# A change to a kernel

A Trainium2 kernel in Tile. Each change is traced through the code before it is run; then its result is given, and at the end why.

## The inputs

From the reference program:

~~~python
D_MODEL = 1024
BATCH = 1
SEQ = 512
DEPTH = 1
CHUNK = 64
N_META = 16
Q_BLOCK = 128
D_MIX = D_MODEL
FOX_HEADS = 8
FOX_HEAD_DIM = 64
FOX_WIDTH = FOX_HEADS * FOX_HEAD_DIM
HG_HEADS = 4
HG_EXPAND = 128
HG_HEAD_V = (D_MIX - FOX_WIDTH) // HG_HEADS
HG_K = HG_HEADS * HG_EXPAND
HG_V = HG_HEADS * HG_HEAD_V
D_FF = -(-8 * D_MODEL // (3 * 256)) * 256
EPS = 1e-6
MASK_VALUE = -1e30
LOG_F_MIN = -30.0
IN_SIZES = (FOX_WIDTH, FOX_WIDTH, FOX_WIDTH, FOX_HEADS, HG_K, HG_K, HG_V, HG_V)
IN_COLS = sum(IN_SIZES)
DEPTH_2 = 2
CONV_WIDTH = 3
D_CONV = D_MODEL
N_RET_HEADS = 4
RET_QK_DIM = 256
RET_V_DIM = 512
D_RET_QK = N_RET_HEADS * RET_QK_DIM
D_RET_V = N_RET_HEADS * RET_V_DIM
ROPE_BASE = 10000.0
RMS_EPS = 1e-6
GN_EPS = 1e-5
D_IN = 4 * D_CONV + 2 * D_RET_QK + 2 * D_RET_V + 2 * D_MODEL
_drawn_inputs = setup_inputs
def setup_inputs(seed=0):
    out = dict(first_inputs(seed))
    for name, value in second_inputs(seed + 1).items():
        if name != "x":
            out[name + "_2"] = value
    return out
def setup_inputs(seed=0):
    import zlib
    import numpy as np
    out = dict(_drawn_inputs(seed))
    spreads = {}
    factors = {'hgrn_norm_w': 2.788, 'conv_b_2': 3.374}
    for name, (base, spread) in spreads.items():
        noise = np.random.default_rng([zlib.crc32(name.encode()), seed]).standard_normal(out[name].shape)
        drawn = base * np.exp(spread * noise) if base else spread * noise
        out[name] = __import__('jax').numpy.asarray(drawn.astype(out[name].dtype))
    for name, factor in factors.items():
        out[name] = (out[name] * factor).astype(out[name].dtype)
    return out
~~~

## The kernel

This version passes the check below. Parts that the changes do not touch are left out, as marked.

~~~python
import numpy as np
import concourse.bass as bass
import concourse.tile as tile
import concourse.bacc as bacc
from concourse import mybir
from concourse.bass_utils import run_bass_kernel_spmd
F32 = mybir.dt.float32
F32R = mybir.dt.float32r
AF = mybir.ActivationFunctionType
ALU = mybir.AluOpType
AX = mybir.AxisListType
DRAM = bass.MemoryType.DRAM
PSUM = bass.MemoryType.PSUM
AHEAD = 60
FILLS = (0, 1, 2, 3, 4, 33, 34, 35)
LAG = 3
LAGO = 2
KEEP = 7
FIRST = 144
# ... lines 20 to 25 stand in the diff
NT = NM + NX
HB = NT // 2
KD = 8
GLOB = (0, 80, 208, 336, 464)
NROW = (80, 128, 128, 128, 64)
WIN = (0, 80, 208, 336, 400)
# ... lines 32 to 34 left out
ALL = ((0, HB), (HB, HB))
XT = ((NM, NX),)
XTH = ((NM, HB - NM), (HB, HB))
X0 = ((0, NX),)
X0H = ((0, HB - NM), (HB - NM, HB))
# ... lines 40 to 49 left out
class Builder:
# ... lines 51 to 54 left out
    def open_common(self, stack):
# ... lines 56 to 58 left out
        self.tp = stack.enter_context(tc.tile_pool(name="tp", bufs=1))
# ... lines 60 to 69 left out
    def ps(self):
        return self.pp.tile([P, 512], F32, name="ps", tag="ps")
    def start(self, gen):
        c = [gen, 0]
        self.chains.append(c)
        self.advance(c)
        return c
    def advance(self, c):
        c[1] = next(c[0], None)
        if c[1] is None:
            self.chains.remove(c)
    def tick(self):
        for c in list(self.chains):
            c[1] -= 1
            if c[1] <= 0:
                self.advance(c)
# ... lines 86 to 89 left out
    def v(self, name, i):
        a, n = VEC[name]
        if isinstance(i, slice):
            return self.vec[:, a + i.start : a + i.stop]
        return self.vec[:, a + i : a + i + 1]
    def wtile(self, name):
        return self.wp.tile([P, 1040], F32 if name == "raw" else F32R, name=f"w{name}", tag=f"w{name}", bufs=3)
    def unit(self, src, pool=None, place=None, ahead=AHEAD):
        nc = self.nc
        cols = src.shape[-1]
        raw = self.wtile("raw")[:, :cols]
        if place:
            hi, lo = (x[:, :cols] for x in place)
        elif pool:
            hi, lo = (pool.tile([P, 1024], F32R, name=f"w{n}", tag=f"w{n}", bufs=KEEP)[:, :cols] for n in ("hi", "lo"))
        else:
            hi, lo = (self.wtile(n)[:, :cols] for n in ("hi", "lo"))
        with self.tc.high_priority(offset=ahead):
            nc.sync.dma_start(raw, src)
            nc.scalar.activation(hi, raw, AF.Copy)
            nc.vector.tensor_tensor(lo, raw, hi.bitcast(F32), ALU.subtract)
        return hi, lo
    def loadr(self, dst, src):
        n = int(np.prod(dst.shape[1:]))
        t = self.wtile("raw")[:, :n]
        if len(dst.shape) == 3:
            t = t.rearrange("p (a b) -> p a b", a=dst.shape[1])
        self.nc.sync.dma_start(t, src)
        self.nc.scalar.activation(dst, t, AF.Copy)
    def split(self, hi, lo, src, eng=None):
        nc = self.nc
        nc.scalar.activation(hi, src, AF.Copy)
        (eng or nc.vector).tensor_tensor(lo, src, hi.bitcast(F32), ALU.subtract)
# ... lines 123 to 127 left out
    def proj(self, units, xs, a, n):
        ps = self.ps()[:, :n]
        todo = [(hi, lo, off + j * P, kt) for hi, lo, ks, off in units for j, kt in enumerate(ks)]
        for i, (hi, lo, co, kt) in enumerate(todo):
            if i and i % KD == 0:
                self.tick()
            self.mm3(
                ps,
                (hi[:, co : co + P], lo[:, co : co + P]),
                (xs[0][:, kt, a : a + n], xs[1][:, kt, a : a + n]),
                i == 0,
# ... lines 139 to 151 stand in the diff
        def split(names, src, hi, lo):
            nc.scalar.activation(hi, src, AF.Copy)
# ... lines 154 to 171 stand in the diff
    def operands(self, xs, half, n, pool, pace, homes):
        nc = self.nc
        more = {k: tuple(pool.tile([P, 4, n], F32R, name=f"{k}{s}") for s in "hl") for k in ("n5", "n6", "m7")}
        X = {
            "m1": tuple(x[:, 0:4, half[0]] for x in xs),
            "m2": tuple(x[:, 4:8, half[0]] for x in xs),
            "m3": tuple(x[:, 4:8, half[1]] for x in xs),
            "m4": tuple(x[:, 0:4, half[1]] for x in xs),
            **more,
        }
        x4 = []
        def whole(out, k, h):
            nc.vector.tensor_tensor(
                out, xs[0][:, k : k + 2, half[h]].bitcast(F32), xs[1][:, k : k + 2, half[h]].bitcast(F32), ALU.add
            )
        def chain():
            yield pace[0]
            for kt in (0, 2):
                t = pool.tile([P, 6 * HB], F32, name="st", tag="sh", bufs=2)
                b11, b12, b22 = (t[:, 2 * n * j : 2 * n * (j + 1)].rearrange("p (k n) -> p k n", k=2) for j in range(3))
                part = lambda name: (x[:, kt : kt + 2] for x in more[name])
                whole(b11, kt, 0)
                whole(b12, kt, 1)
                nc.vector.tensor_tensor(b22, b11, b12, ALU.subtract)
                self.split(*part("n5"), b22)
                yield pace[1]
                whole(b22, 4 + kt, 1)
                nc.vector.tensor_tensor(b12, b12, b22, ALU.subtract)
                self.split(*part("m7"), b12)
                yield pace[1]
                nc.vector.tensor_tensor(b11, b12, b11, ALU.subtract)
                self.split(*part("n6"), b11)
                whole(b22, 4 + kt, 0)
                x4.append(homes[kt // 2]()[:, : 2 * n].rearrange("p (k n) -> p k n", k=2))
                nc.vector.tensor_tensor(x4[-1], b11, b22, ALU.add)
                yield pace[1]
        def fourth():
            for kt in (0, 2):
                self.split(X["m4"][0][:, kt : kt + 2], X["m4"][1][:, kt : kt + 2], x4[kt // 2])
        return X, chain(), fourth
    def seven(self, units, X, n, pool, fourth=None):
        nc = self.nc
        late = None
        def prod(ps, w, x, first):
            for kt in range(4):
                wk = tuple(y[:, kt * P : kt * P + P] for y in w)
                xk = tuple(y[:, kt] for y in x)
                for i, (p, q) in enumerate(((0, 0), (0, 1), (1, 0))):
                    nc.tensor.matmul(
                        ps, wk[p], xk[q], start=first and kt == 0 and i == 0, stop=kt == 3 and i == 2, skip_group_check=True
                    )
        def keep(ps):
            t = pool.tile([P, HB], F32, name="keep", tag="keep", bufs=4)[:, :n]
            nc.scalar.activation(t, ps, AF.Copy)
            return t
        def last(a, c, u, w, sink, part):
            if part == 0:
                prod(a, w["s4"], X["m3"], False)
                sink(0, 1, a, None)
            else:
# ... lines 232 to 238 stand in the diff
            d = self.ps()[:, :n]
            prod(d, w["a12"], X["m2"], True)
            sink(0, 0, d, m1)
            if late:
                last(*late, 0)
            prod(a, w["s2"], X["n6"], False)
            u = keep(a)
            if late:
                last(*late, 1)
            c = self.ps()[:, :n]
            prod(c, w["s3"], X["m7"], True)
            prod(a, w["s1"], X["n5"], False)
            sink(1, 1, c, keep(a))
            late = a, c, u, w, sink
            if fourth:
                fourth()
                fourth = None
        last(*late, 0)
        last(*late, 1)
    def tokproj(self, xs, w0, us, n):
        ps = self.ps()[:, :n]
        for kt in range(KD):
            hi, lo = us[kt // 4]
            c = (kt % 4) * n
            self.mm3(
                ps,
                (xs[0][:, kt, w0 : w0 + P], xs[1][:, kt, w0 : w0 + P]),
                (hi[:, c : c + n], lo[:, c : c + n]),
# ... lines 267 to 271 left out
        ps = self.ps()[: x2.shape[2], :n]
# ... lines 273 to 280 left out
    def metaproj(self, us, n):
        nc = self.nc
        ps = self.tokproj2(self.xm, us, n)
        r = self.tp.tile([P, NX], F32, name="mp", tag="sq", bufs=2)[:NM, :n]
        nc.scalar.activation(r, ps[32 : 32 + NM], AF.Copy)
        nc.vector.tensor_tensor(r, ps[:NM], r, ALU.add)
        return r
    def sqacc(self, acc, src, a, n, first, eng=None, last=False):
        nc = self.nc
        dst = acc[:, a : a + n]
        if first:
            nc.scalar.activation(dst, src, AF.Square)
        else:
            sq = self.tp.tile([P, NX], F32, name="sq", tag="sq", bufs=2)[:, :n]
            nc.scalar.activation(sq, src, AF.Square)
            if last:
                return sq
            (eng or nc.vector).tensor_tensor(dst, dst, sq, ALU.add)
    def stat(self, acc, cols, scale, eps, sq=None):
# ... lines 300 to 302 left out
        m = max(n for _, n in cols)
        for j, (a, n) in enumerate(cols):
            nc.tensor.matmul(st[:n, j : j + 1], acc[:, a : a + n], self.ones, start=True, stop=sq is None)
            if sq is not None:
# ... lines 307 to 316 left out
    def spread(self, r2, cols):
        rb = self.ps()
        o = 0
        for j, (a, n) in enumerate(cols):
            self.nc.tensor.matmul(
                rb[:, o : o + n], r2[:n, j : j + 1].to_broadcast([n, P]), self.ident[:n, :n], start=True, stop=True
            )
            o += n
        return rb[:, :o]
    def normed(self, src, g, dst, a, n, rb):
        nc = self.nc
        if isinstance(g, str):
            g = self.v(g, slice(0, KD))
        for kt in range(KD):
            t = self.tp.tile([P, HB], F32, name="nt", tag="nt", bufs=3)[:, :n]
            nc.vector.scalar_tensor_tensor(t, src[:, kt, a : a + n], g[:, kt : kt + 1], rb, ALU.mult, ALU.mult)
            self.split(dst[0][:, kt, a : a + n], dst[1][:, kt, a : a + n], t, nc.gpsimd if kt % 3 else nc.vector)
    def norm_chain(self, acc, sq, src, g, dst, a, n, waits):
        yield waits[0]
        cols = self.cols(a, n)
        r = self.stat(acc, cols, 1.0 / 1024, 1e-6, sq)
        yield waits[1]
        self.normed(src, g, dst, a, n, self.spread(r, cols))
    def block1(self, stack):
# ... lines 341 to 344 left out
        with tc.tile_pool(name="b1", bufs=1) as b1:
            mixh = tuple(b1.tile([P, 4, NX], F32R, name=f"mixh{s}") for s in "hl")
            fq = b1.tile([P, 4, NX], F32, name="fq")
# ... lines 348 to 352 left out
            xs = tuple(xsp.tile([P, KD, NT], F32R, name=f"xs{s}") for s in "hl")
            us = {}
            for u, s in ((0, 0), (0, 1), (1, 0), (2, 0), (3, 0), (1, 1), (2, 1), (3, 1)):
                a, n = X0H[s]
                if u not in us:
                    us[u] = self.unit(d["w_out"][0, u])
# ... lines 359 to 368 left out
    def out_proj(self, us, u, f, m, h, a, n):
        ps = self.proj([(*us, range(4), f * 512)], m, a, n)
        hv = h[:, 2 * u + f, NM + a : NM + a + n]
        self.nc.vector.tensor_tensor(hv, ps, hv, ALU.add)
    def mixer(self, b1, h, acc, mixh, fq, fk, lf8):
# ... lines 374 to 377 left out
        xs = tuple(hx.tile([P, KD, NT], F32R, name=f"x{s}") for s in "hl")
# ... lines 379 to 392 left out
        with tc.tile_pool(name="lbp", bufs=1) as lp:
# ... lines 394 to 398 left out
            def split0(a, n, ks):
                for kt in ks:
                    x, g = h0[:, kt, a : a + n], self.v("norm_mix", kt)
                    hi, lo = (x_[:, kt, a : a + n] for x_ in xs)
                    nc.scalar.activation(hi, x, AF.Copy, scale=g)
                    nc.vector.scalar_tensor_tensor(lo, x, g, hi.bitcast(F32), ALU.mult, ALU.subtract)
            A, B = (0, FIRST), (FIRST, NT - FIRST)
            zero = self.wtile("hi")[:, :512]
# ... lines 407 to 410 left out
            for k in range(2):
                raw, hi, lo = (self.wtile(n)[:, :1024] for n in ("raw", "hi", "lo"))
# ... lines 413 to 487 left out
        us = ([], [])
# ... lines 489 to 523 left out
        fx = fxs.enter_context(tc.tile_pool(name="fx", bufs=1, side="right"))
        qk = self.fox_heads(fx)
        for _ in self.fox_head(0, qk[0], fq, fk, cc):
            pass
        Vs = tuple(fx.tile([P, 4, 512], F32R, name=f"fV{s}") for s in "hl")
        Ve = fx.tile([P, 512], F32, name="fVe")
        nc.scalar.activation(Ve, fV[:, 4], AF.Copy)
        for t in range(4):
            src = fV[:, t]
# ... lines 533 to 539 left out
        mix = tuple(mp.tile([P, 4, NX], F32R, name=f"mixf{s}") for s in "hl")
# ... lines 541 to 557 left out
        ps = self.tokproj(xs, WIN1[t], self.vus, 256) if t else self.metaproj(self.vus, 256)
# ... lines 559 to 571 left out
        ps = self.tokproj(xs, WIN1[t], us, 260) if t else self.metaproj(us, 260)
# ... lines 573 to 579 left out
    def hgrn_step(self, hc, hd, t, f, omf, V, qT, og, M, Mk, mask, mixh):
# ... lines 581 to 583 left out
            self.lf = tuple(hc.tile([P, 5, P], F32R, name=f"lf{s}", tag=f"lf{s}", bufs=1) for s in "hl")
# ... lines 585 to 618 left out
        if t > 0:
            A = hc.tile([P, 576], F32, name="A", tag="A", bufs=1)
# ... lines 621 to 700 left out
    def fox_heads(self, fx):
        res = []
        for e in range(2):
            sa, sb = (fx.tile([P, NX], F32R, name=f"s{n}{e}") for n in "ab")
# ... lines 705 to 708 left out
    def fox_head(self, hd, qk, fq, fk, cc):
        nc = self.nc
        sa, sb, ma, mb = qk
        own, oth = (slice(a, a + 64) for a in (hd % 2 * 64, 64 - hd % 2 * 64))
        q, k = fq[own, hd // 2], fk[own, hd // 2]
        first = hd == 0
        if not first:
# ... lines 716 to 718 left out
        nc.scalar.activation(sa[own], q, AF.Copy)
        (nc.vector if first else nc.gpsimd).tensor_tensor(sa[oth], q, sa[own].bitcast(F32), ALU.subtract)
        yield
        if first:
# ... lines 723 to 726 left out
        (nc.vector if first else nc.gpsimd).tensor_tensor(mb[own], k, ma[own].bitcast(F32), ALU.subtract)
        yield
        if first:
            nc.scalar.activation(sb[own], q, AF.Copy)
        else:
            nc.gpsimd.tensor_scalar(sb[own], sa[own].bitcast(F32), 1.0, 0.0, ALU.mult, ALU.add)
        nc.gpsimd.tensor_scalar(mb[oth], cc[oth].bitcast(F32), self.sel[oth, hd : hd + 1], 0.0, ALU.mult, ALU.add)
        yield
    def fox(self, qk, mix, fq, fk, fills, Vs, cc):
        tc, nc, d = self.tc, self.nc, self.d
        with tc.tile_pool(name="fh", bufs=1) as fh:
            self.kdp = fh
            PM = [fh.tile([P, NX], F32R, name=f"PM{e}") for e in range(2)]
# ... lines 740 to 742 left out
            for i in range(32 + LAG + LAGO):
                hd, t = divmod(i, 4)
                if i == 0 and i in FILLS:
                    next(fills)
                if i < 32:
                    if t == 0:
                        nxt = self.fox_head(hd + 1, qk[(hd + 1) % 2], fq, fk, cc) if hd < 7 else iter(())
                    if t == 0:
                        PT = [fh.tile([P, 3, NX], F32R, name=f"PT{s}", tag=f"PT{s}", bufs=2) for s in "hl"]
# ... lines 752 to 754 left out
                    next(nxt, None)
                if i in FILLS and i:
                    next(fills)
# ... lines 758 to 762 left out
                self.tick()
    def fox_scores(self, fh, t, qk):
        nc = self.nc
        sa, sb, ma, mb = qk
        xw = slice(t * P, t * P + P)
        ext = NM + (t + 1) * P
        pt = fh.tile([P, NT], F32, name="pt", tag="pt", bufs=LAG + 1)
        st = fh.tile([P, 8], F32, name="fst", tag="fst", bufs=6)
        segs = ((0, ext),) if t < 3 else ALL
        pss = []
        for j, (a, n) in enumerate(segs):
            ps = self.ps()[:, :n]
            ks = slice(a, a + n)
            diag = a + n == ext
            nc.tensor.matmul(ps, sa[:, xw], ma[:, ks], start=True, stop=False)
            nc.tensor.matmul(ps, sb[:, xw], mb[:, ks], start=False, stop=not diag)
            if diag:
                nc.tensor.matmul(ps[:, n - P :], self.idr, self.neg, start=False, stop=True)
            nc.vector.tensor_reduce(st[:, j : j + 1], ps, AX.X, ALU.max, negate=True)
# ... lines 782 to 784 left out
        for j, (a, n) in enumerate(segs):
# ... lines 786 to 791 left out
    def fox_turn(self, t, hd, PT, PM, meta, pt):
        nc = self.nc
        xw = slice(t * P, t * P + P)
        px = self.ps()
        for i in range(t + 1):
            a = NM + i * P
# ... lines 798 to 801 left out
        nc.tensor.transpose(pm[:NM, xw], pt[:, :NM], self.ident)
        k = min(t + 1, 3)
        src = px[:, : k * P].rearrange("p (i n) -> p i n", n=P)
        hi, lo = (x[:, :k, xw] for x in PT[:2])
        self.split(hi, lo, src)
        if t == 3:
            nc.scalar.activation(PT[2], px[:, 3 * P :], AF.Copy)
            self.split(PM[:NM], PM[32 : 32 + NM], pm[:NM])
    def fox_out(self, hd, PT, PM, mix, Vs):
        nc = self.nc
        hp = (hd % 2) * 64
        hr = slice(hp, hp + 64)
        po = self.ps()
        vc = slice(hd // 2 * P, hd // 2 * P + P)
        for j in range(2):
            nc.tensor.matmul(po, Vs[j][:, 0, vc], PM, start=j == 0, stop=False)
        for i in range(4):
            xw = slice(i * P, NX)
# ... lines 820 to 823 left out
        hi, lo = (x[hr, hd // 2] for x in mix)
        self.split(hi, lo, po[hr])
    def ffn(self, h, acc, xs, last_chain):
        tc, nc, d = self.tc, self.nc, self.d
        NF = 22
        NA = 8
        PLAIN = 4
        SPLIT = 4
        hn = NX // 2
        HALF = (slice(NM, NM + hn), slice(NM + hn, NT))
# ... lines 834 to 840 stand in the diff
            def act_out(i, g, up, c):
# ... lines 842 to 859 stand in the diff
                    c = slice(h * hn, h * hn + hn)
                    if j:
                        nc.vector.tensor_tensor(u[:, c], ps, other, ALU.subtract)
                        if h == 0:
                            act_out(i, g, u, slice(0, NX))
# ... lines 865 to 870 left out
            def pairs(i0, i1):
                for i in range(i0, i1):
                    yield d["w_gate"][i], d["w_up"][i], sink(i)
            def down(i, i0, i1):
                us = []
                for a in range(i0, i1, KD):
                    k = min(KD, i1 - a)
                    hi, lo = self.unit(d["w_down"][i, :, a * P : (a + k) * P])
                    us.append((hi, lo, range(a - i0, a - i0 + k), 0))
                return us
            def down_out(i, us, a, n):
                ps = self.proj(us, act, a, n)
                hv = h[:, i, NM + a : NM + a + n]
                nc.vector.tensor_tensor(hv, ps, hv, ALU.add)
# ... lines 885 to 903 stand in the diff
                down_out(i, down(i, 0, NA), *X0[0])
            self.seven(pairs(NA, NF), X, hn, ff)
            for i in range(KD):
                self.sqacc(acc, h[:, i, :NM], 0, NM, i == 0)
            self.start(self.norm_chain2(acc, h, "pre0", xs, 0, NM))
            acc2 = self.tp.tile([P, NT], F32, name="acc2", tag="acc", bufs=1)
            wg = self.tp.tile([P, KD], F32, name="wg")
            nc.vector.tensor_tensor(wg, self.v("norm_final", slice(0, KD)), self.v("pre0", slice(0, KD)), ALU.mult)
            def square(to, hv, a, n, i, weighed):
                scale = self.v("norm_final", i) if weighed else 1.0
                if i == 0:
                    nc.scalar.activation(to[:, a : a + n], hv, AF.Square, scale=scale)
                    return
                t = ff.tile([P, NX], F32, name="sq2", tag=("fg", "fu")[weighed], bufs=2)[:, :n]
                nc.scalar.activation(t, hv, AF.Square, scale=scale)
# ... lines 919 to 924 left out
            for i, segs in parts:
                us = down(i, NA, NF)
                for a, n in segs:
                    hv = down_out(i, us, a, n)
                    sq = [square(x, hv, NM + a, n, i, j) for j, x in enumerate((acc, acc2))]
                    self.tick()
                    if i == KD - 1:
                        self.enter = self.start(self.final_chain(acc, acc2, sq, h, xs, wg, NM + a, n))
    def final_chain(self, acc, acc2, sq, h, xs, wg, a, n):
        nc = self.nc
        yield 1
# ... lines 936 to 949 left out
        yield 1
        both = self.spread(r2[:, k : 2 * k], cols)
        self.normed(h, wg, xs, a, n, both)
        yield 3
        rb = self.spread(r2, cols)
        for kt in range(KD):
            hv = h[:, kt, a : a + n]
            nc.vector.scalar_tensor_tensor(hv, hv, self.v("norm_final", kt), rb, ALU.mult, ALU.mult)
    def norm_chain2(self, acc, src, g, dst, a, n, more=None):
        cols = self.cols(a, n)
        r = self.stat(acc, cols, 1.0 / 1024, 1e-6, more)
        yield 1
        self.normed(src, g, dst, a, n, self.spread(r, cols))
    def layers(self, stack, h, acc, xs):
# ... lines 964 to 967 left out
        def pair(side):
            p = tc.tile_pool(name="xp", bufs=1, side=side)
            pools.append(p)
            pool = p.__enter__()
            return tuple(pool.tile([P, KD, NT], F32R, name=f"xp{s}") for s in "hl")
        xs1 = self.layer2(0, h, False, acc, yb, xs, lambda: pair("left"))
        self.xsp.__exit__(None, None, None)
        self.layer2(1, h, True, acc, yb, xs1, lambda: pair("right"))
# ... lines 976 to 978 left out
    def layer2(self, l, h, last, acc, yb, xs, other):
        tc, nc, d = self.tc, self.nc, self.d
        w = d[f"w2_{l}"]
        B = lambda i: self.v(f"b{l}", i)
        col = {"c_h": 0, "c_b": 8, "c_c": 16, "c_z": 24, "r_q": 32, "r_k": 40, "r_z": 64, "g_a": 80, "g_b": 88}
        wu = {"c_h": 0, "c_b": 8, "c_c": 16, "c_z": 24, "r_q": 32, "r_k": 40, "r_z": 48, "g_a": 64, "g_b": 72}
        q0 = NM if last else 0
        OUT = XT if last else ALL
        OUTC = ((NM - 2, HB - NM + 2 + 8), (HB + 8, HB - 8)) if last else ALL
# ... lines 988 to 995 stand in the diff
        HALF = (slice(t1, t1 + hn), slice(t2, t2 + hn))
        all_ = slice(t1, t2 + hn)
        with tc.tile_pool(name=f"dr{l}", bufs=1, space=DRAM) as dr, tc.tile_pool(name=f"sv{l}", bufs=1) as svp:
            rot = {nm: [dr.tile([P, 2, NT], F32, name=f"r{nm}{i}") for i in range(4)] for nm in "qk"}
            zd = [dr.tile([P, NT], F32, name=f"z{i}") for i in range(16)]
            vd = [[dr.tile([P, 512], F32, name=f"v{i}_{t}") for t in range(5)] for i in range(4)]
# ... lines 1002 to 1005 left out
            with tc.tile_pool(name=f"cv{l}", bufs=1) as cv:
                room = (lambda: self.tp.tile([P, NT], F32, name="x4", tag="acc", bufs=1), lambda: tile_("y", 1))
                X, prep, prep4 = self.operands(xs, HALF, hn, cv, (3, 5) if last else (2, 3), room)
                tile_ = lambda tag, bufs=2, extra=0: cv.tile([P, NT + extra], F32, name=tag, tag=tag, bufs=bufs)
                flat = yb.rearrange("p k n -> p (k n)")
                view = lambda i: flat[:, 2 * NT * i : 2 * NT * (i + 1)].rearrange("p (o n) -> p o n", o=2)
                cs, rots, rt2 = view(0), (view(1), view(2)), view(3)
                x2 = []
# ... lines 1014 to 1025 stand in the diff
                        if t < 4:
                            ps = self.tokproj(xs, WIN[t], us, 256)
                        else:
                            if not x2:
                                x2.append(cv.tile([P, KD, P], F32R, name="x2", tag="sl", bufs=2))
                                for j in range(2):
                                    nc.scalar.activation(
                                        x2[0][:, :, 64 * j : 64 * j + 64], xs[1 - j][:, :, GLOB[t] :].bitcast(F32), AF.Copy
                                    )
                            ps = self.tokproj2(x2[0], us, 256)
                            add = cv.tile([P, 512], F32, name="va", tag="o1", bufs=2)[:, 256:]
                            nc.scalar.activation(add[p], ps[:64], AF.Copy)
                            nc.gpsimd.tensor_tensor(add[p], add[p], bv[p], ALU.add)
                        self.tick()
                        v = cv.tile([P, 512], F32, name="vp", tag=("o0", "o1")[vn[0] % 2], bufs=2)[:, :256]
                        vn[0] += 1
                        nc.vector.scalar_tensor_tensor(
                            v[p], ps[p], 1.0, add[p], ALU.mult, ALU.add, accum_out=sv[p, hd, t, c : c + 1]
                        )
                        nc.sync.dma_start(vd[hd][t][p, cc], v[p])
                def turned(nm, hd, n, src, a):
                    r = rots[n % 2]
                    i = 2 * hd
                    k = src[0].shape[-1]
                    c, s = cs[:, 0, a : a + k], cs[:, 1, a : a + k]
                    for half, (f1, f2, op) in enumerate(((c, s, ALU.subtract), (s, c, ALU.add))):
                        r1, r2 = r[:, half, a : a + k], rt2[:, half, a : a + k]
                        nc.vector.scalar_tensor_tensor(r1, src[0], B(col[f"r_{nm}"] + i), f1, ALU.add, ALU.mult)
                        nc.vector.scalar_tensor_tensor(r2, src[1], B(col[f"r_{nm}"] + i + 1), f2, ALU.add, ALU.mult)
# ... lines 1055 to 1061 stand in the diff
                        self.tick()
                def conv(i, u):
                    y = tile_("y", 1)
                    nc.vector.tensor_scalar(y[:, q0:], u[:, q0:NT], self.v(f"cw{l}", i), self.v(f"cb{l}", i), ALU.mult, ALU.add)
                    for j in (1, 2):
                        nc.vector.scalar_tensor_tensor(
# ... lines 1068 to 1070 left out
                def sink(done):
                    o = [tile_("o0"), tile_("o1")]
                    def f(i, h, ps, other):
                        dst = o[i][:, HALF[h]]
# ... lines 1075 to 1084 left out
                def conv_in(i):
                    def done(cc, ch):
                        u = tile_("u", 1, 2)
                        if not last:
                            nc.vector.memset(u[:, 0:2], 0.0)
                        nc.scalar.activation(cc[:, all_], cc[:, all_], AF.Identity, bias=B(col["c_c"] + i))
                        nc.vector.scalar_tensor_tensor(
                            u[:, 2 + t1 : 2 + t2 + hn], ch[:, all_], B(col["c_h"] + i), cc[:, all_], ALU.add, ALU.mult
# ... lines 1093 to 1095 left out
                def conv_gate(i):
                    def done(cb, cz):
                        y = ys[i]
                        nc.vector.scalar_tensor_tensor(y[:, q0:], cb[:, q0:], B(col["c_b"] + i), y[:, q0:], ALU.add, ALU.mult)
                        nc.scalar.activation(cz[:, q0:], cz[:, q0:], AF.Silu, bias=B(col["c_z"] + i))
                        nc.gpsimd.tensor_tensor(y[:, q0:], y[:, q0:], cz[:, q0:], ALU.mult)
                        self.split(ych[:, i, q0:], ycl[:, i, q0:], y[:, q0:])
                    return sink(done)
                def gates(name, i, func, dst):
                    def done(*o):
                        for j in range(2):
                            nc.scalar.activation(o[j][:, q0:], o[j][:, q0:], func, bias=B(col[name] + i + j))
# ... lines 1108 to 1111 left out
                def pairs():
                    turn = [(nm, hd) for hd in range(4) for nm in ("q" if last else "kq")]
                    for i in range(KD):
                        if i < len(turn):
                            nm, hd = turn[i]
                            u = wu[f"r_{nm}"] + 2 * hd
                            yield w[u], w[u + 1], rope(nm, hd, i)
                        u = wu["r_z"] + 2 * i
                        yield w[u], w[u + 1], gates("r_z", 2 * i, AF.Silu, zd)
                        yield w[wu["c_c"] + i], w[wu["c_h"] + i], conv_in(i)
                        yield w[wu["c_b"] + i], w[wu["c_z"] + i], conv_gate(i)
                        nm, j = ("g_a", "g_b")[i // 4], i % 4 * 2
                        u = wu[nm] + j
                        yield w[u], w[u + 1], gates(nm, j, AF.Sigmoid, gd[nm])
                enter = self.enter
                early = ((0, 0), (0, 1), (1, 0), (1, 1))
                t1_, t2_ = (cv.tile([P, 6 * HB], F32R, name="e", tag="sh", bufs=2) for _ in range(2))
                t3_ = cv.tile([P, 6 * HB], F32R, name="e", tag="sl", bufs=2)
                t4_ = cv.tile([P, 1536], F32R, name="e", tag="sf", bufs=1)
                m = {k: [x.rearrange("p k n -> p (k n)") for x in X[k]] for k in ("n5", "n6", "m7")}
                places = ((None, None), (m["n5"], m["n6"]), (m["m7"], (t2_, t4_)), ((t1_, t3_), None))
                us = []
                for (hd, c), pl in zip(early, places):
                    us.append([self.unit(d[f"wv{l}"][hd, c, k], place=pl[k], ahead=EARLY) for k in range(2)])
                    values(hd, c, (0, 1), us[-1])
                self.finish(enter)
                nc.sync.dma_start(cs, d["cs"])
                for k in (0, 3, 2, 1):
# ... lines 1140 to 1146 stand in the diff
                self.finish(prep)
                self.seven(pairs(), X, hn, cv, prep4)
            with tc.tile_pool(name=f"rt{l}", bufs=1) as rt, tc.tile_pool(name=f"rl{l}", bufs=1) as rl:
                rt.tile([P, 296], F32, name="gap")
                qk = {nm: tuple(rt.tile([P, 2, NT], F32R, name=f"{nm}{s}") for s in "hl") for nm in "qk"}
                end = {nm: rt.tile([P, 2, 64], F32, name=f"{nm}end") for nm in "qk"}
                V = tuple(rt.tile([P, 4, 512], F32R, name=f"V{s}") for s in "hl")
# ... lines 1154 to 1170 left out
                def load_qk(hd):
                    for nm in "kq":
                        s = q0 if nm == "q" else 0
                        for half in range(2):
                            t = tmp()
                            with tc.high_priority(offset=0 if hd else EARLY):
                                nc.sync.dma_start(t[:, s:], rot[nm][hd][:, half, s:])
                            self.split(qk[nm][0][:, half, s:], qk[nm][1][:, half, s:], t[:, s:])
                            nc.scalar.activation(end[nm][:, half], t[:, GLOB[4] :], AF.Copy)
                    nc.sync.dma_start(D0, d["D0"][hd])
                    nc.sync.dma_start(D1, d["D1"][hd])
                def load_v(hd):
                    for t in range(5):
                        p = slice(PO[t], P)
# ... lines 1185 to 1194 left out
                    for j in range(4):
                        z = rt.tile([P, NT], F32, name="z", tag="z", bufs=4)
                        nc.sync.dma_start(z[:, q0:], zd[4 * hd + j][:, q0:])
                        zs[hd].append(z)
                def load_g(i):
                    if i < KD:
# ... lines 1201 to 1210 stand in the diff
                        nc.vector.tensor_tensor(yb[:, i, q0:], yb[:, i, q0:], m[:, q0:], ALU.add)
                def scores(hd):
                    for t in range(5):
                        for a, n in OUT if t == 0 else ((GLOB[t], NT - GLOB[t]),):
                            ps = self.ps()
                            for kt in range(2):
# ... lines 1217 to 1226 left out
                            p = slice(PO[t], PO[t] + NROW[t])
# ... lines 1228 to 1234 left out
                            self.split(S[0][p, o0 : o0 + n], S[1][p, o0 : o0 + n], st[p, :n])
                def attend(hd):
                    oacc = self.tp.tile([P, NT], F32, name="oacc", tag="acc", bufs=1)
                    for j in range(4):
                        for a, n in OUTA:
                            ps = self.ps()[:, :n]
                            ts_ = [t for t in range(5) if GLOB[t] < a + n]
                            for i, t in enumerate(ts_):
                                s0 = max(a, GLOB[t])
                                m = a + n - s0
                                p = slice(PO[t], PO[t] + NROW[t])
# ... lines 1246 to 1249 left out
                                self.mm3(
                                    ps[:, s0 - a :],
                                    (V[0][p, t, j * P : j * P + P], V[1][p, t, j * P : j * P + P]),
                                    (S[0][p, so : so + m], S[1][p, so : so + m]),
                                    i == 0,
                                    i == len(ts_) - 1,
# ... lines 1256 to 1262 stand in the diff
                    r = self.stat(oacc, sum(cols, []), 1.0 / 512, 1e-5)
                    yield 1
                    k = 0
                    for (a, n), c in zip(OUT, cols):
                        nc.vector.tensor_copy(rs[:, a : a + n], self.spread(r[:, k : k + len(c)], c))
                        k += len(c)
                def gated(hd):
# ... lines 1270 to 1275 left out
                    for j in range(4):
                        self.split(*(x[:, j, q0:] for x in (rr3 if hd == 3 else rr)), zs[hd][j][:, q0:])
# ... lines 1278 to 1280 left out
                def retout(hd, us):
                    for u in us:
                        hi, lo = self.unit(d[f"wr{l}"][hd, u])
                        for f in range(2):
# ... lines 1285 to 1292 left out
                            for a, n in OUT if i < KD - 1 else OUTH:
                                ps = self.proj([(hi, lo, range(4), f * 512)], rr3 if hd == 3 else rr, a, n)
# ... lines 1295 to 1299 left out
                                else:
                                    nc.vector.tensor_tensor(t[:, a : a + n], ps, g[:, a : a + n], ALU.mult)
                                    nc.vector.tensor_tensor(dst, dst, t[:, a : a + n], ALU.add)
                                    if i == KD - 1:
                                        self.split(xh[:, i, a : a + n], xl[:, i, a : a + n], dst)
                                self.tick()
                            if hd == 2:
                                (nc.vector if i % 2 else nc.gpsimd).tensor_tensor(y, y, g[:, q0:], ALU.mult)
                                if m is not None:
                                    nc.vector.tensor_tensor(y, y, m[:, q0:], ALU.add)
                            elif hd == 3 and i < KD - 1:
                                self.split(xh[:, i, q0:], xl[:, i, q0:], y)
# ... lines 1312 to 1315 left out
                conv_end(0)
                load_v(0)
                conv_end(1)
                scores(0)
                load_z(0)
# ... lines 1321 to 1334 stand in the diff
                    if hd < 3:
                        load_v(hd + 1)
                    retout(hd - 1, (2, 3))
                    self.finish(c)
                    gated(hd)
# ... lines 1340 to 1344 left out
                    conv_end(4 + hd)
                retout(3, range(4))
        pacc = self.tp.tile([P, NT], F32, name="pacc", tag="acc", bufs=1)
        with self.tc.tile_pool(name=f"wo{l}", bufs=1) as wo:
# ... lines 1349 to 1351 left out
            for i, (a, n) in parts:
                if i not in us:
                    us[i] = self.unit(d[f"wo{l}"][i], None if i < KD - KEEP else wo)
                ps = self.proj([(*us[i], range(KD), 0)], xs, a, n)
                sq = self.sqacc(pacc, ps, a, n, i == 0, last=i == KD - 1)
                nc.scalar.activation(yb[:, i, a : a + n], ps, AF.Copy, scale=self.v(f"post{l}", i))
                self.tick()
                if i == KD - 1:
                    self.enter = self.start(self.post_chain(h, f"pre{l + 1}", last, acc, pacc, sq, yb, yc, a, n))
        return yc
# ... lines 1362 to 1372 stand in the diff
        for i, k in ((0, 2), (2, 2), (4, 1), (5, 1), (6, 1), (7, 1)) if tail else ((0, 2), (2, 2), (4, 2), (6, 2)):
            eng, x = (nc.gpsimd, rs) if tail and i >= KD - 2 else (nc.vector, rb)
            y, hv = yb[:, i : i + k, a : a + n], h[:, i : i + k, a : a + n]
# ... lines 1376 to 1382 stand in the diff
        if not last:
            yield 3
            yield from self.norm_chain2(acc, h, g, nxt, a, n, pacc[:, a : a + n])
def ftiles(w):
    K, F = w.shape
# ... lines 1388 to 1390 left out
def pack2(i, arrays, l):
    w = np.asarray(i["w_in_2"])[l]
    arrays[f"w2_{l}"] = np.concatenate([ftiles(w[:, : 48 * P]), ftiles(w[:, 64 * P :])])
    wv = w[:, 48 * P : 64 * P].reshape(2, 4, P, 4, 2, 256)
    arrays[f"wv{l}"] = wv.transpose(3, 4, 0, 2, 1, 5).reshape(4, 2, 2, P, 1024)
# ... lines 1396 to 1403 left out
def pack1(i, arrays):
# ... lines 1405 to 1413 left out
    arrays["w_gate"] = ftiles(np.asarray(i["w_ffn_gate"])[0])
    arrays["w_up"] = ftiles(np.asarray(i["w_ffn_up"])[0])
# ... lines 1416 to 1420 left out
    arrays["meta2"] = np.asarray(i["meta_2"]).T.reshape(KD, P, NM).transpose(1, 0, 2)
# ... lines 1422 to 1427 left out
def tables():
# ... lines 1429 to 1434 left out
    chunk = np.where(tok < NM, 0, 1 + (tok - NM) // 64)
# ... lines 1436 to 1465 left out
        h, acc, xs = b.block1(st)
        b.layers(st, h, acc, xs)
def kernel(**i):
# ... lines 1469 to 1476 left out
    d["out"] = nc.dram_tensor("out", (P, KD, NX), F32, kind="ExternalOutput").ap()
# ... lines 1478 to 1480 left out
    return r.results[0]["out"].transpose(2, 1, 0).reshape(1, NX, 1024)
~~~

## The check

Each version is built for the chip and then run in the instruction-level simulator with its race detector on. The run must end, and the outputs must be finite and agree with the reference within bounds. A version can fail by a data race, a semaphore race, a deadlock, NaN or inf, wrong values, a read of memory that it has not written, or a refusal by the build. The simulator fills memory that was never written with NaN and refuses most reads of bytes that still belong to an earlier tile. Tile gives a tile its slot at its first write; tiles of one tag take their slots in the order in which the code first writes them, while other ready work may be reordered; a deadlock over slots is found when the kernel is built. The race detector takes semaphore waits and drains, with what follows from them, as order. Queue order serves between TensorE's matmuls and transposes, except in the row-tile case below; on another engine it does not order a compute instruction's write after an earlier compute instruction's read, whatever the distance. It also counts as data races, when nothing orders them, two engines on one PSUM bank and 32-partition quadrant, reads included; two matmuls from different row tiles of one tiling mode into one bank and quadrant; and two Pool instructions in which different Q7 cores both read or both write the same 16 partitions, the cores being counted from each operand's start partition. A wait on an engine's compute instruction covers its earlier compute instructions. Most reads of SBUF or PSUM bytes last written under another tensor's name are refused, padding included.

## Change 1, to the kernel above

~~~diff
--- before.py
+++ after.py
@@ -20,6 +20,7 @@
 WARM = 9
 PAIRAHEAD = 130
 EARLY = 130
+FIRSTPAIR = 80
 P = 128
 NM = 16
 NX = 512
@@ -139,13 +140,13 @@
                 i == len(todo) - 1,
             )
         return ps
-    def fproj(self, src, xs, segs, tick=True, ahead=AHEAD):
-        hi, lo = self.unit(src, ahead=ahead)
+    def fproj(self, src, xs, segs, tick=True):
+        hi, lo = self.unit(src)
         for a, n in segs:
             yield self.proj([(hi, lo, range(KD), 0)], xs, a, n), a, n
             if tick:
                 self.tick()
-    def pair(self, sa, sb, pool):
+    def pair(self, sa, sb, pool, first):
         nc = self.nc
         H = 512
         parts = {}
@@ -154,18 +155,23 @@
             nc.vector.tensor_tensor(lo, src, hi.bitcast(F32), ALU.subtract)
             for j, name in enumerate(names):
                 parts[name] = (hi[:, j * H : j * H + H], lo[:, j * H : j * H + H])
-        with self.tc.high_priority(offset=PAIRAHEAD):
+        with self.tc.high_priority(offset=FIRSTPAIR if first else PAIRAHEAD):
             ra, rb = (self.wtile("raw")[:, : 2 * H] for _ in range(2))
             nc.sync.dma_start(ra, sa)
             nc.sync.dma_start(rb, sb)
             sf = pool.tile([P, 3 * H], F32, name="sf", tag="sf", bufs=1)
             a11, a12, a21, a22 = ra[:, :H], ra[:, H:], rb[:, :H], rb[:, H:]
             s2, s3, s4 = (sf[:, j * H : j * H + H] for j in range(3))
+            def split_a():
+                split(("a11", "a12"), ra, *(self.wtile(n)[:, : 2 * H] for n in ("hi", "lo")))
+            if first:
+                split_a()
             nc.vector.tensor_tensor(s3, a21, a11, ALU.add)
             nc.vector.tensor_tensor(a21, a21, a22, ALU.add)
             nc.vector.tensor_tensor(s2, a21, a11, ALU.add)
             nc.vector.tensor_tensor(s4, s2, a12, ALU.add)
-            split(("a11", "a12"), ra, *(self.wtile(n)[:, : 2 * H] for n in ("hi", "lo")))
+            if not first:
+                split_a()
             split(("s2", "s3", "s4"), sf, *(pool.tile([P, 6 * HB], F32R, name=f"s{n}", tag=f"s{n}", bufs=2)[:, : 3 * H] for n in "hl"))
             split(("s1", "a22"), rb, *(self.wtile(n)[:, : 2 * H] for n in ("hi", "lo")))
         return parts
@@ -232,7 +238,7 @@
                 prod(c, w["a22"], X["m4"], False)
                 sink(1, 0, c, u)
         for sa, sb, sink in units:
-            w = self.pair(sa, sb, pool)
+            w = self.pair(sa, sb, pool, fourth is not None)
             a = self.ps()[:, :n]
             prod(a, w["a11"], X["m1"], True)
             m1 = keep(a)
@@ -834,7 +840,7 @@
         with tc.tile_pool(name="ff", bufs=1) as ff:
             act = tuple(ff.tile([P, NF - NA, NX], F32R, name=f"act{s}") for s in "hl")
             room = lambda: self.tp.tile([P, NT], F32, name="x4", tag="acc", bufs=1)
-            X, prep, prep4 = self.operands(xs, HALF, hn, ff, (0, 1), (room, lambda: tile_("fu")))
+            X, prep, prep4 = self.operands(xs, HALF, hn, ff, (2, 1), (room, lambda: tile_("fu")))
             gs = {}
             def tile_(tag):
                 return ff.tile([P, NX], F32, name=tag, tag=tag, bufs=2)
@@ -842,18 +848,15 @@
                 nc.vector.tensor_tensor(g[:, c], g[:, c], up, ALU.mult)
                 k = i if i < NA else i - NA
                 self.split(act[0][:, k, c], act[1][:, k, c], g[:, c])
-            def gate(i, segs, up, us=None, ahead=AHEAD):
+            def gate(i, a, n, up):
                 if i not in gs:
                     gs[i] = tile_("fg")
-                us = us or self.unit(d["w_up" if up else "w_gate"][i], ahead=ahead)
-                for a, n in segs:
-                    c = slice(a - NM, a - NM + n)
-                    ps = self.proj([(*us, range(KD), 0)], xs, a, n)
+                c = slice(a - NM, a - NM + n)
+                for ps, _, _ in self.fproj(d["w_up" if up else "w_gate"][i], xs, ((a, n),)):
                     if up:
                         act_out(i, gs[i], ps, c)
                     else:
                         nc.scalar.activation(gs[i][:, c], ps, AF.Silu)
-                    self.tick()
             def sink(i):
                 g, u = tile_("fg"), tile_("fu")
                 def f(j, h, ps, other):
@@ -885,19 +888,16 @@
                 return hv
             for i in range(KD):
                 nc.sync.dma_start(h[:, i, :NM], d["meta2"][:, i])
-            m = {k: [x.rearrange("p k n -> p (k n)") for x in X[k]] for k in ("n5", "n6", "m7")}
-            m["s"] = [ff.tile([P, 6 * HB], F32R, name="e", tag=f"s{n}", bufs=2) for n in "hl"]
-            first = [(0, False, "n5"), (0, True, "m7"), (1, False, "n6"), (1, True, "s")]
-            us = [self.unit(d["w_up" if up else "w_gate"][i], place=m[k], ahead=EARLY) for i, up, k in first]
             for s in XTH:
                 if s is not XTH[0]:
                     self.finish(last_chain)
-                for (i, up, _), u in zip(first, us):
-                    gate(i, (s,), up, u)
-            prep = self.start(prep)
+                    prep = self.start(prep)
+                for i in range(2):
+                    gate(i, *s, False)
+                    gate(i, *s, True)
             for i in range(2, PLAIN):
                 for up in (False, True):
-                    gate(i, XTH, up, ahead=AHEAD if i < PLAIN - 1 else EARLY)
+                    gate(i, *XT[0], up)
             self.finish(prep)
             self.seven(pairs(PLAIN, NA), X, hn, ff, prep4)
             for i in range(KD):
@@ -988,8 +988,8 @@
         OUTA = XT if last else ((0, 208), (208, 320))
         OUTH = XTH if last else ALL
         xh, xl = xs
-        def fp(name, i, segs, tick=True, ahead=AHEAD):
-            return self.fproj(w[wu[name] + i], xs, segs, tick, ahead), B(col[name] + i)
+        def fp(name, i, segs, tick=True):
+            return self.fproj(w[wu[name] + i], xs, segs, tick), B(col[name] + i)
         yc = other()
         ych, ycl = yc
         t1, t2, hn = (NM - 4, HB + 6, HB - 6) if last else (0, HB, HB)
@@ -1014,12 +1014,12 @@
                 vn = [0]
                 bvs = cv.tile([P, 512], F32, name="bv", tag="u", bufs=1)
                 nv = [0]
-                def values(hd, c, ts_, us=None, ahead=AHEAD):
+                def values(hd, c, ts_, us=None):
                     bv = bvs[:, nv[0] % 2 * 256 : nv[0] % 2 * 256 + 256]
                     nv[0] += 1
                     cc = slice(c * 256, c * 256 + 256)
                     nc.sync.dma_start(bv, d[f"bv{l}"][hd : hd + 1, cc].to_broadcast([P, 256]))
-                    us = us or [self.unit(d[f"wv{l}"][hd, c, k], ahead=ahead) for k in range(2)]
+                    us = us or [self.unit(d[f"wv{l}"][hd, c, k]) for k in range(2)]
                     for t in ts_:
                         p = slice(PO[t], P)
                         add = bv
@@ -1055,7 +1055,7 @@
                         nc.gpsimd.tensor_tensor(r1, r1, r2, op)
                     nc.sync.dma_start(rot[nm][hd][:, :, a : a + k], r[:, :, a : a + k])
                 def plain_keys(hd):
-                    g1, g2 = (fp("r_k", 2 * hd + j, ALL, False, AHEAD if hd < 3 else EARLY)[0] for j in range(2))
+                    g1, g2 = (fp("r_k", 2 * hd + j, ALL, False)[0] for j in range(2))
                     for p1, a, n in g1:
                         self.tick()
                         turned("k", hd, hd, (p1, next(g2)[0]), a)
@@ -1140,7 +1140,7 @@
                     values(*early[k], (2, 3, 4), us[k])
                 prep = self.start(prep)
                 for hd, c in ((2, 0), (2, 1), (3, 0), (3, 1)):
-                    values(hd, c, range(5), ahead=EARLY if (hd, c) == (3, 1) and not last else AHEAD)
+                    values(hd, c, range(5))
                 if last:
                     for hd in range(4):
                         plain_keys(hd)
@@ -1201,10 +1201,14 @@
                         gas[i] = rt.tile([P, NT], F32, name="ga", tag="ga", bufs=2)
                         nc.sync.dma_start(gas[i][:, q0:], gd["g_a"][i][:, q0:])
                 def conv_end(i):
+                    for _ in conv_steps(i):
+                        pass
+                def conv_steps(i):
                     load_g(i + 1)
                     m = rt.tile([P, NT], F32, name="mt", tag="mt", bufs=1)
                     for ps, a, n in self.fproj(d[f"wc{l}"][i], yc, OUT if i < 3 else OUTH):
                         nc.vector.tensor_tensor(m[:, a : a + n], ps, gas[i][:, a : a + n], ALU.mult)
+                        yield
                     if i < KD - 1:
                         nc.sync.dma_start(gd["mix"][i][:, q0:], m[:, q0:])
                     else:
@@ -1256,7 +1260,7 @@
                                 )
                             nc.scalar.activation(o[:, j, a : a + n], ps, AF.Copy)
                             self.sqacc(oacc, o[:, j, a : a + n], a, n, j == 0)
-                    return self.start(spread(oacc, 2 if last and hd else 1))
+                    return self.start(spread(oacc, 2 if last or hd == 0 else 1))
                 def spread(oacc, wait):
                     yield wait
                     cols = [self.cols(a, n) for a, n in OUT]
@@ -1321,14 +1325,17 @@
                 load_qk(1)
                 conv_end(2)
                 c = attend(0)
+                conv_end(3)
                 load_v(1)
-                conv_end(3)
+                half = conv_steps(4)
+                next(half)
                 self.finish(c)
                 gated(0)
                 scores(1)
                 load_qk(2)
                 load_z(1)
-                conv_end(4)
+                for _ in half:
+                    pass
                 for hd in range(1, 4):
                     retout(hd - 1, (0, 1))
                     c = attend(hd)
@@ -1362,11 +1369,17 @@
     def post_chain(self, h, g, last, acc, pacc, sq, yb, nxt, a, n):
         nc, d = self.nc, self.d
         yield 1
+        tail = last and a + n == NT
         cols = self.cols(a, n)
+        idle = self.ps() if tail else None
+        def busy(k):
+            for _ in range(k if tail else 0):
+                nc.tensor.matmul(idle[:, :NX // 2], nxt[0][:, 0, NM : NM + P], nxt[0][:, 0, NM : NM + NX // 2], start=True, stop=True)
+        busy(3)
         r = self.stat(pacc, cols, 1.0 / 1024, 1e-6, sq)
+        busy(8)
         yield 1
         rb = self.spread(r, cols)
-        tail = last and a + n == NT
         if tail:
             rs = self.tp.tile([P, HB], F32, name="rbs", tag="nt", bufs=3)[:, :n]
             nc.scalar.activation(rs, rb, AF.Copy)
@@ -1376,7 +1389,7 @@
             eng.tensor_tensor(y, y, x.rearrange("p (o t) -> p o t", o=1).to_broadcast([P, k, n]), ALU.mult)
             eng.tensor_tensor(hv, hv, y, ALU.add)
             if last:
-                nc.sync.dma_start(d["out"][:, i : i + k, a - NM : a - NM + n], hv)
+                (nc.scalar if tail and i in (2, 5, 7) else nc.sync).dma_start(d["out"][:, i : i + k, a - NM : a - NM + n], hv)
             else:
                 for j in range(i, i + k):
                     self.sqacc((acc, pacc)[j % 2], h[:, j, a : a + n], a, n, j < 2, nc.gpsimd if j % 2 else None)
~~~

### Trace

1. The hunks, in order.
- New constant `FIRSTPAIR = 80`.
- `fproj` loses `ahead`. `pair` gains `first`.
- `pair`: priority 80 on the first pair, and `split_a` moves ahead of the four adds (tags `wraw`, `whi`, `wlo`, `sf`).
- `seven` passes `fourth is not None`.
- `ffn`: `prep` pace becomes `(2, 1)` (tags `sh`, `acc`, `fu`).
- `gate` takes one segment and loads its own weights.
- `ffn` opening: placed units removed, `prep` started before the second-half gates, gates 2 and 3 run at n = 512.
- `fp`, `values`, `plain_keys` and the last `values` loop: priority only.
- `conv_end` becomes the generator `conv_steps` (tags `mt`, `ga`, `ps`).
- The `spread` wait becomes 2 for `hd == 0`.
- `conv_end(3)` moves before `load_v(1)`, and `conv_steps(4)` is split around `gated(0)` and `scores(1)`.
- `post_chain`: PSUM tile `idle`, 11 matmuls, and three output DMAs moved to `nc.scalar`.

2. `pair`: does the early `split_a` see a changed operand? It reads `ra` only. The single in-place add is `tensor_tensor(a21, a21, a22, ...)`, which writes `rb`. `ra` is never modified, so `a11` and `a12` keep their values. The first-write order in `whi` is still a, then s1/a22, with 2 of 3 slots used per pair.

3. `gate` shapes. HB = 264, `XTH = ((16, 248), (264, 264))`, `XT = ((16, 512),)`. The slice `c` is 0:248, then 248:512, and 0:512 for i = 2, 3. A 512-column fp32 output fills one 2 KiB bank, which the Trainium skill, "PSUM — Partial Sum Buffer", gives as the limit for one matmul. `fproj` ticks once after the loop body. With `range(KD)`, `i and i % KD == 0` never fires for i = 0..7, so each gate call is exactly one tick.

4. Does `prep` read `xs` before it is written? `self.finish(last_chain)` precedes `self.start(prep)`, so both halves are traced as written. `start` runs the chain to `yield pace[0]`, leaving the counter at 2. The second-half ticks run as follows.
- Tick 1 (gate 0): counter 1.
- Tick 2 (up 0): kt = 0, tile `st`, split n5.
- Tick 3 (gate 1): m7.
- Tick 4 (up 1): n6, `x4[0]` in tag `acc`.
- Tick 5 (gate 2): kt = 2, second `st`.
- Tick 6 (up 2): m7.
- Tick 7 (gate 3): `x4[1]` in tag `fu`.
- Tick 8: the chain ends.

n5, n6 and m7 no longer hold weights, so the early writes overwrite nothing. The chain only reads `xs`, and the overwrite of `xs` comes in `fourth`, after the plain gates.

5. Slots in `ffn`. Tag `fg` has 2 slots. g0 and g1 are live through both halves. g2 is first written at gate 2, after g0's last reader, `act_out(0)` of the second half. `sh` now has one user fewer: st, st, then the pair's tile, which waits only on the finished n6 and x4 reads. `x4[0]` takes the single `acc` slot after `last_chain` has finished, and every reader of the earlier `acc` tile is traced before it. In `fu`, `x4[1]` holds one slot and the first sink's `u` takes the other. `fourth()` frees `x4[1]` before the second sink writes.

6. `conv_end(3)` before `load_v(1)`. The `spread` chain starts with wait 2 in both layers. For i = 3 the segments are `OUTH`, two of them, so two ticks. Tick 2 runs `stat(oacc)` and yields 1. `next(half)` stops at the `yield` before `fproj`'s tick, so `finish(c)` completes the chain. `rs` is written before `gated(0)`. `load_v(1)` overwrites V after `attend(0)`, and Tile orders that write after the reads.

7. The split `conv_steps(4)`: what stays live across the gap? The PSUM tile of segment 0 is consumed by `tensor_tensor(m[:, a : a + n], ps, ...)` before the `yield`. Four things stay live: `hi` and `lo` (one slot each of 3), `m` (`mt`, 1 slot), `gas[4]` and `gas[5]`.
- `load_g(5)` needs the slot of `gas[3]`, whose readers ended in `conv_end(3)`.
- `load_qk` uses `tmp()` and `self.split`, and `load_z` uses tag `z`. Neither calls `unit`.
- If code in the gap took an `mt` tile, it would wait on m's DMA. That DMA waits on segment-1 matmuls queued behind `scores(1)`, which could close a cycle.
- The printed `scores` lines take only `ps`. The definitions of `tmp`, `st` and the body of `gated` are left out.
- The `m` in `retout` is a local of `retout`, not this tile, and comes after the drain loop.

The drain writes segment 1, then `gd["mix"][4]` is stored from `m[:, q0:]`. `OUTH` covers 16..528 in the last layer and 0..528 in the other, so no unwritten byte is read.

8. `post_chain`: who wrote `nxt[0][:, 0, 16:272]`? `nxt` is `yc`. `conv_gate(0)` writes `ych[:, 0, q0:]` under that name, with q0 = 16 in the last layer, so columns 16..143 and 16..271 are written. `norm_chain2` does not rewrite `yc` when `last` is true. The pool from `pair("right")` is appended to `pools` and outlives `layer2`. Both operands are F32R in SBUF, with K = M = 128 and N = 256, which is even and contiguous. `start=True, stop=True` makes each matmul its own group.

9. PSUM neighbours of `busy`. `idle` is a separate `[P, 512]` tile, so it owns a bank while live. Its start flag clears bits in that bank only, per the same PSUM page, so the `stat` group is undisturbed. All eleven matmuls use the full 128 rows. They are same-tile TensorE writes, for which queue order counts. When `idle` takes a slot, Tile waits on that slot's earlier readers. `idle` has no reader, so its release depends only on its own matmuls, and `rb` can follow it. The tail is the last part, so beside `idle` only the `stat` tile and the other half's `rb` can be live. The `ps` slot count is left out. `seven` already holds a, c, the next a and d together, which is more than this needs.

10. DMAs on `nc.scalar`. The Trainium skill, "DMA: Bandwidth & Descriptors", lists ACT as a hardware descriptor queue for plain copies. Source and destination are both F32, so there is no cast. i = 2 (k = 2), 5 and 7 write disjoint rows of `out`. Each waits on its `hv` add. The add for i = 7 reads `rs`, whose `activation` is traced earlier on ScalarE, so the wait cannot block its own producer.

11. Priorities 60 and 80 change only issue timing. First writes within a tag keep code order. SBUF use does not grow.

12. Weighing. No printed line gives a race, an unwritten read or a changed value. The riskiest new access is the `busy` read of `nxt[0]`, closed by `self.split(ych[:, i, q0:], ycl[:, i, q0:], y[:, q0:])`. Next comes a slot cycle on `mt` across the split convolution, which no printed line in the gap creates. The forecast is a pass, with a build-time deadlock as the residual risk.

Verdict before the run: it passes the check (chance of passing: 80 in 100).

### Result

The version passed the check. It also gave the right result on a Trainium2 chip.

## Why change 1 passed

A near version read memory that it had not written, or went out of bounds:

~~~text
RuntimeError: Attempt to read data for sbuf tensor xph_17785 (id: 1896) accessed memory that's potentially conflicting with
  - xsh_3930 (line 359, 
~~~

From that version to this one:

~~~diff
--- before.py
+++ after.py
@@ -1375,5 +1375,5 @@
         def busy(k):
             for _ in range(k if tail else 0):
-                nc.tensor.matmul(idle[:, :NX // 2], nxt[0][:, 0, :P], nxt[0][:, 0, : NX // 2], start=True, stop=True)
+                nc.tensor.matmul(idle[:, :NX // 2], nxt[0][:, 0, NM : NM + P], nxt[0][:, 0, NM : NM + NX // 2], start=True, stop=True)
         busy(3)
         r = self.stat(pacc, cols, 1.0 / 1024, 1e-6, sq)
~~~

The weakest place is the `busy` matmul in `post_chain`, which reads `nxt[0]`, the `yc` tile named `xph`. It runs only when `tail` is true, so only in the last layer, where `q0 = NM if last else 0` gives 16. The printed writer, `self.split(ych[:, i, q0:], ycl[:, i, q0:], y[:, q0:])`, leaves columns 0 to 15 untouched, and `norm_chain2` into `nxt` sits under `if not last`.

The offsets `NM : NM + P` and `NM : NM + NX // 2` keep both operands in columns 16 to 143 and 16 to 271, all written. The convolution's reads of `yc` through `OUT` and `OUTH` also start at 16.

The near version read `:P` and `: NX // 2`, so both operands took in columns 0 to 15. The message names a read of `xph_17785` conflicting with `xsh_3930`. `self.xsp.__exit__` runs just before the last layer opens `pair("right")`, so those bytes likely still belonged to `xsh`. The message names no instruction, but this matmul is the only line that differs.

The rule comes from the check and the message: most reads of bytes last written under another tensor's name are refused. `idle` has no reader, so stale operands would likely not reach the output on a chip; not run.

The trace in hindsight. The forecast was right. Step 8 decided it, tracing the `busy` operands to columns written from `q0` = 16.

Step 10 is false at "The add for i = 7 reads `rs`": the multiply into `y` reads `rs`, and the add reads `hv` and `y`. Step 9 is false at "only the `stat` tile and the other half's `rb`": the last `proj` tile, read by the copy into `yb`, can also be live.

Left-out lines carried step 5 (the earlier `acc` tile), step 6 (`finish`, the body of `load_v`), step 7 (`tmp`, `gated`), step 8 (when `pools` close) and step 9 (`ps` slots). The build and run settle the `mt` and `ps` deadlock doubts.

To carry over. When a change adds filler matmuls whose result nobody reads, check each operand's column range against what was written under that tile's name in the branch where they run, above all where a per-layer offset such as `q0` leaves leading columns unwritten.
